# A change to a kernel

A Trainium2 kernel in Tile. Each change is traced through the code before it is run; then its result is given, and at the end why.

## The inputs

From the reference program:

~~~python
D_MODEL = 1024
BATCH = 1
SEQ = 256
DEPTH = 2
HEAD_DIM = 64
Q_BLOCK = 128
MIX_W = 256
N_BRANCH = 4
SB_HEADS = 4
NSA_HEADS = 4
NSA_GATES = 3
CMP_LEN = 32
CMP_STRIDE = 16
SEL_LEN = 64
SEL_TOPK = 16
WINDOW = 512
RET_HEADS = 4
RET_CHUNK = 128
GLA_HEADS = 4
GLA_DK = 32
GLA_DV = 64
GLA_LOWRANK = 16
GLA_TAU = 16.0
GLA_CHUNK = 64
PEER_HEADS = 8
N_KEYS = 128
N_EXPERTS = N_KEYS * N_KEYS
PEER_TOPK = 16
PEER_QDIM = 256
PEER_BLOCK = 128
DN_ALPHA = (2 * DEPTH) ** 0.25
DN_BETA = (8 * DEPTH) ** -0.25
LN_EPS = 1e-5
NEG = -1e30
IN_WIDTHS = (
    MIX_W, MIX_W, MIX_W,
    NSA_HEADS * HEAD_DIM,
    HEAD_DIM, HEAD_DIM, HEAD_DIM, HEAD_DIM, HEAD_DIM, HEAD_DIM,
    NSA_HEADS * NSA_GATES,
    MIX_W, MIX_W, MIX_W, MIX_W,
    GLA_HEADS * GLA_DK, GLA_HEADS * GLA_DK,
    GLA_HEADS * GLA_DV, GLA_HEADS * GLA_DV,
    GLA_LOWRANK,
    N_BRANCH * D_MODEL,
)
IN_TOTAL = sum(IN_WIDTHS)
kernel_name = 'hybrid_sb_nsa_ret_gla_peer_deepnorm'
def setup_inputs(seed: int = 0) -> dict:
    key = jax.random.key(seed)
    ks = jax.random.split(key, 24)
    f32 = jnp.float32
    L = DEPTH
    def nrm(k, shape, scale):
        return jax.random.normal(k, shape, f32) * scale
    return {
        'x': nrm(ks[0], (BATCH, SEQ, D_MODEL), 1.0),
        'ln_in_g': 1.0 + nrm(ks[1], (D_MODEL,), 0.02),
        'ln_in_b': nrm(ks[2], (D_MODEL,), 0.02),
        'w_in': nrm(ks[3], (L, D_MODEL, IN_TOTAL), D_MODEL ** -0.5),
        'nsa_cmp_pos': nrm(ks[4], (L, CMP_LEN, HEAD_DIM), 0.1),
        'nsa_cmp_wk': nrm(ks[5], (L, CMP_LEN * HEAD_DIM, HEAD_DIM), (CMP_LEN * HEAD_DIM) ** -0.5),
        'nsa_cmp_wv': nrm(ks[6], (L, CMP_LEN * HEAD_DIM, HEAD_DIM), (CMP_LEN * HEAD_DIM) ** -0.5),
        'ret_gn_g': 1.0 + nrm(ks[7], (L, MIX_W), 0.02),
        'ret_gn_b': nrm(ks[8], (L, MIX_W), 0.02),
        'gla_w_alpha': nrm(ks[9], (L, GLA_LOWRANK, GLA_HEADS * GLA_DK), GLA_LOWRANK ** -0.5),
        'gla_b_alpha': nrm(ks[10], (L, GLA_HEADS * GLA_DK), 0.1),
        'gla_norm_g': 1.0 + nrm(ks[11], (L, GLA_HEADS * GLA_DV), 0.02),
        'w_branch': nrm(ks[12], (L, N_BRANCH, MIX_W, D_MODEL), DN_BETA * MIX_W ** -0.5),
        'w_out': nrm(ks[13], (L, D_MODEL, D_MODEL), DN_BETA * D_MODEL ** -0.5),
        'ln1_g': 1.0 + nrm(ks[14], (L, D_MODEL), 0.02),
        'ln1_b': nrm(ks[15], (L, D_MODEL), 0.02),
        'peer_wq': nrm(ks[16], (L, D_MODEL, PEER_HEADS * PEER_QDIM), D_MODEL ** -0.5),
        'peer_keys': nrm(ks[17], (L, PEER_HEADS, 2, N_KEYS, PEER_QDIM // 2), (PEER_QDIM // 2) ** -0.5),
        'peer_u': nrm(ks[18], (L, N_EXPERTS, D_MODEL), D_MODEL ** -0.5),
        'peer_v': nrm(ks[19], (L, N_EXPERTS, D_MODEL), DN_BETA * PEER_HEADS ** -0.5),
        'ln2_g': 1.0 + nrm(ks[20], (L, D_MODEL), 0.02),
        'ln2_b': nrm(ks[21], (L, D_MODEL), 0.02),
    }
def setup_inputs(seed=0):
    import zlib
    import numpy as np
    out = dict(_drawn_inputs(seed))
    spreads = {}
    factors = {'nsa_cmp_pos': 5.289,
     'ret_gn_g': 25.381,
     'ret_gn_b': 25.373,
     'gla_w_alpha': 4.853,
     'gla_b_alpha': 8.0,
     'gla_norm_g': 24.595,
     'nsa_cmp_wk': 3.246}
    for name, (base, spread) in spreads.items():
        noise = np.random.default_rng([zlib.crc32(name.encode()), seed]).standard_normal(out[name].shape)
        drawn = base * np.exp(spread * noise) if base else spread * noise
        out[name] = jnp.asarray(drawn.astype(out[name].dtype))
    for name, factor in factors.items():
        out[name] = (out[name] * factor).astype(out[name].dtype)
    return out
~~~

## The kernel

This version passes the check below. Parts that the changes do not touch are left out, as marked.

~~~python
import math
from contextlib import ExitStack, nullcontext
import numpy as np
import concourse.bass as bass
import concourse.tile as tile
from concourse import mybir
from concourse._compat import with_exitstack
F32 = mybir.dt.float32
F32R = mybir.dt.float32r
BF16 = mybir.dt.bfloat16
I32 = mybir.dt.int32
U32 = mybir.dt.uint32
# ... lines 13 to 16 left out
P = 128
S = 256
D = 1024
ND = D // P
DEPTH = 2
ALPHA = (2 * DEPTH) ** 0.25
EPS = 1e-5
NEG = -1e30
NB = 128
RUNS = [16, 8, 5, 4, 3, 2, 2, 2] + [1] * 8
# ... lines 27 to 36 stand in the diff
    COFF[_n] = (_o, _w)
    _o += _w
CWID = _o
def make_consts():
    c = np.zeros((P, CWID), np.float64)
    def put(name, a):
        o, w = COFF[name]
# ... lines 44 to 63 stand in the diff
        m = 1 << j
        ref = (t_ // (2 * m)) * 2 * m + m - 1
        upper = (t_ // m) % 2 == 1
        glat[:, j] = np.where(upper, (s_ > ref) & (s_ <= t_), (s_ > t_) & (s_ <= ref)) / 16.0
# ... lines 68 to 84 stand in the diff
    for h in range(4):
        for k in range(15):
            sel[k, h * 32 + k] = 1.0
    put("sel", sel)
    put("ones", np.ones((P, 128)))
    masks = np.zeros((P, 7, 64), np.int32)
    for j in range(7):
        m = 1 << j
        full = ((s_ // (2 * m)) == (t_ // (2 * m))) & ((s_ // m) % 2 == 0)
        masks[:, j] = full[:, (i // m) % 2 == 1]
    iota = np.tile(np.arange(128, dtype=np.float32), (P, 1))
    small = np.concatenate([np.eye(P, dtype=np.float32), iota], axis=1)
    return c.astype(np.float32), masks.reshape(P, 7 * 64), small
def lay_out(x, ln_in_g, ln_in_b, w_in, nsa_cmp_pos, nsa_cmp_wk, nsa_cmp_wv, ret_gn_g, ret_gn_b,
            gla_w_alpha, gla_b_alpha, gla_norm_g, w_branch, w_out, ln1_g, ln1_b,
            peer_wq, peer_keys, peer_u, peer_v, ln2_g, ln2_b):
    A = lambda v: np.ascontiguousarray(np.asarray(v))
    w_in = A(w_in)
    L = w_in.shape[0]
# ... lines 104 to 106 left out
    cols += r(256, 256) + r(0, 256)
    cols += r(1024, 64) + r(1088, 64) + r(1152, 64) + r(1280, 64)
    cols += r(768, 256) + r(1676, 256) + r(1420, 256) + r(2188, 256) + r(2956, 256)
    assert len(cols) == N_T * P
    cols += r(3228, 4096)
    wt = w_in[:, :, cols].reshape(L, ND, P, N_T + 32, P).transpose(0, 3, 2, 1, 4)
    c1 = r(512, 256) + r(1932, 256)
    c2 = r(2700, 256) + r(1216, 64) + r(1344, 64) + r(1408, 12) + r(3212, 16)
    wn1 = w_in[:, :, c1].reshape(L, 4, 2, P, 512).transpose(0, 1, 3, 2, 4)
# ... lines 116 to 122 stand in the diff
    wq = A(peer_wq).reshape(L, ND, P, 16, P).transpose(0, 3, 2, 1, 4)
    keys = A(peer_keys).transpose(0, 4, 1, 2, 3).reshape(L, P, 16, P)
    u = A(peer_u).reshape(L, NB, P, ND, P).transpose(0, 1, 4, 3, 2)
    v = A(peer_v).reshape(L, NB, P, D)
    consts, masks, small = make_consts()
    d = dict(
        x=A(x).reshape(S, D), ln_in_g=A(ln_in_g), ln_in_b=A(ln_in_b), wt=wt, wn1=wn1, wn2=wn2, pos=pos, wk=wk, wv=wv,
        chan=chan, walpha=A(gla_w_alpha), balpha=A(gla_b_alpha).reshape(L, 1, P),
        wbr=A(w_branch).reshape(L, 4, 2, P, D), wout=A(w_out).reshape(L, ND, P, D),
        ln1_g=A(ln1_g), ln1_b=A(ln1_b), wq=wq, keys=keys, u=u, v=v, ln2_g=A(ln2_g), ln2_b=A(ln2_b),
        consts=consts, masks=masks, small=small,
    )
    return {k: np.ascontiguousarray(a) for k, a in d.items()}
@with_exitstack
def trunk(ctx: ExitStack, tc: tile.TileContext, a: dict, out: bass.AP):
    nc = tc.nc
    L = a["wt"].shape[0]
    mm = nc.tensor.matmul
    act = nc.scalar.activation
    tt = nc.vector.tensor_tensor
    ts = nc.vector.tensor_scalar
    stt = nc.vector.scalar_tensor_tensor
    root = ctx.enter_context(tc.tile_pool(name="root", bufs=1))
    stream = ctx.enter_context(tc.tile_pool(name="stream", bufs=3))
# ... lines 147 to 149 left out
    tiny = ctx.enter_context(tc.tile_pool(name="tiny", bufs=2))
    small = root.tile([P, 256], F32, name="small")
    nc.sync.dma_start(small, a["small"])
    identr = small[:, 0:128]
# ... lines 154 to 159 left out
    xh = root.tile([P, ND, S], F32R, name="xh")
    xl = root.tile([P, ND, S], F32R, name="xl")
    def bank(name):
        return psr.tile([P, 512], F32, tag="rot", name=name)
    def abank(name):
        return psa.tile([P, 512], F32, tag="att", name=name)
    def two(name):
        return psb[0].tile([P, 2, 512], F32, tag="two", name=name)
    def split(raw, hi, lo, pool=False):
        act(hi, raw, AF.Copy)
        if pool:
            nc.gpsimd.tensor_tensor(lo, raw, hi.bitcast(F32), op=ALU.subtract)
        else:
            last_lo[0] = tt(lo, raw, hi.bitcast(F32), op=ALU.subtract)
    last_lo, last_mm, ln_end = [None], [None], [None]
    def unit(src, shape=(P, D), pool=False, where=None):
        raw = stream.tile(list(shape), F32, tag="raw", name="raw")
        nc.sync.dma_start(raw, src)
        hi = (where or stream).tile(list(shape), F32R, tag="hi", name="hi")
        lo = (where or stream).tile(list(shape), F32R, tag="lo", name="lo")
        split(raw, hi, lo, pool)
        return hi, lo
    def three(o, ah, al, bh, bl, start, stop):
# ... lines 183 to 190 stand in the diff
        v = tiny.tile(shape, F32, tag=tag + "v", name=tag + "v")
        nc.gpsimd.tensor_scalar(v, var, EPS, None, op0=ALU.add)
        nc.gpsimd.tensor_tensor(v, v, mhalf[:, :shape[1]], op=ALU.pow)
        return v
    def layer_norm(get, g_src, b_src, pool, last=None):
        g = pool.tile([P, D], F32, tag="lng", name="lng", bufs=1)
        b = pool.tile([P, D], F32, tag="lnb", name="lnb", bufs=1)
        for t_, s_ in ((g, g_src), (b, b_src)):
            nc.sync.dma_start(t_, bass.AP(tensor=s_.tensor, offset=s_.offset, ap=[[0, P], [1, D]]))
        def block(tb):
# ... lines 201 to 208 left out
            for k in range(2):
                c = slice(k * 512, k * 512 + 512)
# ... lines 211 to 231 left out
    def natural(y, parts, first, last, tbs=(0, 1)):
        for tb, half in ((0, None), (1, 0), (1, 1)):
            if tb not in tbs:
                continue
            sl = slice(tb * P, (tb + 1) * P)
            for n, (ah, al, hi, lo) in enumerate(parts):
                for h in ((0, 1) if half is None else (half,)):
                    hs = slice(h * 512, h * 512 + 512)
                    o = y[tb][h]
                    mm(o, ah[:, sl], hi[:, hs], start=first and n == 0, stop=False)
                    mm(o, ah[:, sl], lo[:, hs], start=False, stop=False)
                    mm(o, al[:, sl], hi[:, hs], start=False, stop=last and n == len(parts) - 1)
    def accumulators(es, name):
        py = es.enter_context(tc.tile_pool(name=name, bufs=1, space=PSUM, reuse_waits="tile"))
        return [[py.tile([P, 512], F32, name=f"y{tb}{h}") for h in range(2)] for tb in range(2)]
    def mixing(l):
        with ExitStack() as es:
            mg = es.enter_context(tc.tile_pool(name=f"mg{l}", bufs=1, side="right"))
            mix = mg.tile([P, ND, S], F32, name="mix")
            eb = es.enter_context(ExitStack())
# ... lines 252 to 257 stand in the diff
                    tblock(a["wt"][l, b0 + j], o[:, j * S:(j + 1) * S])
                act(dst, o[:, :n * S].rearrange("p (j t) -> p j t", j=n) if n > 1 else o[:, :S], func, scale=scale)
            def new(name, n=2):
                return at.tile([P, n, S] if n > 1 else [P, S], F32, name=name)
            v1 = at.tile([P, 2, 512], F32, name="v1")
            v2 = at.tile([P, 2, 412], F32, name="v2")
            def nchunk(src, dst, w, guard=False):
                o2 = two("o_n")
                for ks_ in ((0, 1), (2, 3)):
                    us = []
                    for k2 in ks_:
                        with tc.issue_after(ln_end[0].ins) if guard and k2 else nullcontext():
                            us.append(unit(src[l, k2], (P, 2, w)))
                    for tb in range(2):
                        sl = slice(tb * P, (tb + 1) * P)
                        o = o2[:, tb, :w]
                        for k2, (hi, lo) in zip(ks_, us):
                            for j in range(2):
                                k = 2 * k2 + j
                                mm(o, xh[:, k, sl], hi[:, j, :], start=k == 0, stop=False)
# ... lines 278 to 301 stand in the diff
            def gate_blocks(n):
                g = at.tile([P, ND, S], F32, tag="gates", name="gates", bufs=2)
                for j in range(4):
                    o = bank("o_m")
                    for i in range(2):
                        tblock(a["wt"][l, N_T + 8 * n + 2 * j + i], o[:, i * S:(i + 1) * S])
                    act(g[:, 2 * j:2 * j + 2, :], o.rearrange("p (j t) -> p j t", j=2), AF.Copy)
# ... lines 309 to 315 stand in the diff
                    o = bank("o_p")
                    for i in range(2):
                        d = 2 * dp + i
                        for c in range(2):
                            hi, lo = us[c]
                            three(o[:, i * S:(i + 1) * S], hi[:, d * P:(d + 1) * P], lo[:, d * P:(d + 1) * P],
                                  oh[:, c, :], ol[:, c, :], c == 0, c == 1)
                    ov = o.rearrange("p (j t) -> p j t", j=2)
                    g_ = gates[n][:, 2 * dp:2 * dp + 2, :]
                    m_ = mix[:, 2 * dp:2 * dp + 2, :]
                    if not first:
                        tt(m_, ov, g_, op=ALU.mult)
                    else:
                        tt(g_, ov, g_, op=ALU.mult)
                        (nc.gpsimd.tensor_tensor if n != 2 else tt)(m_, m_, g_, op=ALU.add)
                first.append(n)
            def stick_breaking():
                ob = abank("ob")
                obv = ob.rearrange("p (j t) -> p j t", j=2)
                for hb in range(2):
                    z = two("z")
                    for par in range(2):
                        rows = slice(64 * par, 64 * par + 64)
                        mm(z[:, par, 0:256], sbk[rows, hb, 0:128], sbq[rows, hb, :], start=True, stop=True)
                        mm(z[:, par, 256:384], sbk[rows, hb, 128:256], sbq[rows, hb, 128:256], start=False, stop=True, skip_group_check=True)
                    zv = z[:, :, 0:384]
                    e = tmp.tile([P, 2, 384], F32, tag="sbe", name="sbe")
                    act(e, zv, AF.Abs)
                    act(e, e, AF.Exp, scale=-1.0)
                    act(e, e, AF.Ln, bias=onec)
                    sp = tmp.tile([P, 2, 384], F32, tag="sbsp", name="sbsp")
                    stt(sp, zv, 0.0, e, op0=ALU.max, op1=ALU.add)
                    for q in (0, 256):
                        tt(sp[:, :, q:q + P], sp[:, :, q:q + P], C("sbmask")[:, None, :].to_broadcast([P, 2, P]), op=ALU.mult)
                    for par in range(2):
                        mm(z[:, par, 0:256], C("negtri"), sp[:, par, 0:256], start=False, stop=False, skip_group_check=True)
# ... lines 352 to 359 stand in the diff
                        vv = lambda sb: v1[:, sb, h * 64:(h + 1) * 64]
                        mm(obv[rows, hb, :], vv(0), w[:, par, 0:256], start=True, stop=False)
                        mm(obv[rows, hb, 128:256], vv(1), w[:, par, 256:384], start=False, stop=True)
                out_split(0, obv)
            def nsa():
                blk = []
                for src, nm in ((kc0, "bk"), (vc0, "bv")):
                    b_ = at.tile([P, 16, 15], F32, name=nm)
                    sv = src.rearrange("p (b i j) -> p b i j", b=16, i=8)
                    for j in range(2):
                        rows = slice(64 * j, 64 * j + 64)
                        for i1 in range(2):
                            tt(b_[rows, 8 * i1:8 * i1 + 8, :].rearrange("p i c -> p c i"),
                               sv[rows, i1:i1 + 15, :, j],
                               pos[rows, None, 8 * i1:8 * i1 + 8].to_broadcast([64, 15, 8]), op=ALU.add)
# ... lines 375 to 383 stand in the diff
                vc = at.tile([15, 64], F32, name="vc")
                act(vc, cv[:15, :64], AF.Copy)
                cr = abank("cr")
                mm(cr[:, :64], C("sel")[:15, :], vc, start=True, stop=True)
                vbd = at.tile([P, 2, P], F32, name="vbd")
                nc.vector.memset(vbd, 0.0)
                for h in range(4):
                    act(vbd[32 * h:32 * h + 32, h // 2, (h % 2) * 64:(h % 2) * 64 + 64], cr[32 * h:32 * h + 32, :64], AF.Copy)
                ce = two("ce")
                E, O = ce[:, 0, :], ce[:, 1, :]
                pc = at.tile([P, 2, 4, 32], F32, name="pc")
                nc.vector.memset(pc, 0.0)
                for tb in range(2):
                    for h in range(4):
                        base, hb = (h % 2) * 64, h // 2
                        rows = slice(base, base + 64)
                        bk = (E, O)[h % 2]
                        c0 = (tb * 2 + hb) * 16
                        mm(bk[:, c0:c0 + 15], nq[rows, hb, tb * P:(tb + 1) * P], kcT[rows, :], start=True, stop=True)
                cb = C("cmpb").rearrange("p (b h c) -> p b h c", b=2, h=4)
                for par, bk in enumerate((E, O)):
                    tt(pc[:, :, par::2, 0:15], bk[:, 0:64].rearrange("p (b h c) -> p b h c", b=2, h=2)[:, :, :, 0:15],
                       cb[:, :, par::2, :], op=ALU.add)
                pcv = pc.rearrange("p b h c -> p (b h) c")
                mx = tiny.tile([P, 8], F32, tag="cmx", name="cmx")
                nc.vector.tensor_reduce(mx, pcv[:, :, 0:15], axis=AX.X, op=ALU.max)
                tt(pcv[:, :, 0:15], pcv[:, :, 0:15], mx[:, :, None].to_broadcast([P, 8, 15]), op=ALU.subtract)
                act(pcv[:, :, 0:15], pcv[:, :, 0:15], AF.Exp)
                sm = tiny.tile([P, 8], F32, tag="csm", name="csm")
                nc.vector.tensor_reduce(sm, pcv[:, :, 0:15], axis=AX.X, op=ALU.add)
                nc.vector.reciprocal(sm, sm)
                smv = sm.rearrange("p (b h) -> p b h", b=2)
                tt(smv, smv, ng[:, :, 0::3], op=ALU.mult)
                tt(smv, smv, C("anyc")[:, :, None].to_broadcast([P, 2, 4]), op=ALU.mult)
                tt(pcv[:, :, 0:15], pcv[:, :, 0:15], sm[:, :, None].to_broadcast([P, 8, 15]), op=ALU.mult)
                pt = abank("cpt")
                for tb in range(2):
                    nc.tensor.transpose(pt[:, tb * P:(tb + 1) * P], pc[:, tb].rearrange("p h c -> p (h c)"), ident)
                pcT = at.tile([P, S], F32, name="pcT")
                act(pcT, pt[:, :S], AF.Copy)
                ob = abank("nob")
# ... lines 425 to 431 stand in the diff
                        w_ = (tb + 1) * P
                        sc = tmp.tile([P, 4, w_], F32, tag=f"w{2 * tb + 2}", name="nsc")
                        bk = two("nse")
                        bv_ = bk.rearrange("p r (j s) -> p r j s", j=2)
                        for par in range(2):
# ... lines 437 to 449 stand in the diff
                        for sb in range(tb + 1):
                            bk = abank("npt")
                            for h in range(4):
                                nc.tensor.transpose(bk[:, h * P:(h + 1) * P], sc[:, h, sb * P:(sb + 1) * P], ident)
                            act(pT[:, sb, :, tb * P:(tb + 1) * P], bk.rearrange("p (h t) -> p h t", h=4), AF.Copy)
                    for par in range(2):
                        vv = lambda sb: v2[:, sb, 256 + 64 * br:320 + 64 * br]
                        mm(obv[par * 64:par * 64 + 64, :, :], vv(0), pT[:, 0, par::2, :], start=False, stop=False, skip_group_check=True)
                        mm(obv[par * 64:par * 64 + 64, :, 128:256], vv(1), pT[:, 1, par::2, 128:256], start=False, stop=br == 1, skip_group_check=True)
                out_split(1, obv)
            def finish(n, og, sil_t, gi, bi):
                pt = abank("fpt")
                for tb in range(2):
                    for c in range(2):
                        nc.tensor.transpose(pt[:, (c * 2 + tb) * P:(c * 2 + tb + 1) * P], og[:, tb, c * P:(c + 1) * P], ident)
                y = tmp.tile([P, 2, S], F32, tag="fy", name="fy")
                ptv = pt.rearrange("p (c t) -> p c t", c=2)
                for c in range(2):
                    if bi is not None:
                        ts(y[:, c], ptv[:, c], chan[:, gi, c:c + 1], chan[:, bi, c:c + 1], op0=ALU.mult, op1=ALU.add)
                    else:
                        ts(y[:, c], ptv[:, c], chan[:, gi, c:c + 1], None, op0=ALU.mult)
                tt(y, y, sil_t, op=ALU.mult)
                out_split(n, y)
            def retention():
                dc = C("ret").rearrange("p (h t) -> p h t", h=4)
                o = abank("ro")
                ov = o.rearrange("p (b h d) -> p b h d", b=2, h=4)
                for hb in range(2):
                    z = two("rz")
                    for par in range(2):
                        rows = slice(64 * par, 64 * par + 64)
# ... lines 482 to 488 stand in the diff
                        mm(ov[:, 0, h, :], w[:, par, 0:128], vv(0), start=True, stop=True)
                        mm(ov[:, 1, h, :], w[:, par, 128:256], vv(0), start=True, stop=False)
                        mm(ov[:, 1, h, :], w[:, par, 256:384], vv(1), start=False, stop=True)
                og = tmp.tile([P, 2, 4, 64], F32, tag="og", name="og")
                act(og, ov, AF.Copy)
                ogv = og.rearrange("p b h d -> p (b h) d")
                st = tiny.tile([P, 8, 6], F32, tag="rst", name="rst")
                mv = tiny.tile([P, 8, 2], F32, tag="rmv", name="rmv")
# ... lines 497 to 500 left out
                tt(ogv, ogv, mv[:, :, 0:1].to_broadcast([P, 8, 64]), op=ALU.subtract)
                tt(ogv, ogv, rs[:, :, None].to_broadcast([P, 8, 64]), op=ALU.mult)
                return lambda: finish(2, og.rearrange("p b h d -> p b (h d)"), silr, 0, 1)
            def gla():
                x0 = abank("ga")
                for tb in range(2):
                    sl = slice(tb * P, (tb + 1) * P)
                    mm(x0[:, sl], lrT[:, sl], wal, start=True, stop=False)
                    mm(x0[:, sl], C("ones")[:1, :], bal, start=False, stop=True)
# ... lines 510 to 517 left out
                for tb in range(2):
                    sl = slice(tb * P, (tb + 1) * P)
# ... lines 520 to 547 left out
                for hp in range(2):
                    hs = (2 * hp, 2 * hp + 1)
                    for tb in range(2):
                        sl = slice(tb * P, (tb + 1) * P)
# ... lines 552 to 566 left out
                    for tb in range(2):
                        place(big, 64 * tb, tb, hs, 6)
                    act(atto[:, 2 * hp:2 * hp + 2, :], big[:, :, P:2 * P], AF.Copy)
                o = abank("go")
                ov = o.rearrange("p (b h d) -> p b h d", b=2, h=4)
                for h in range(4):
                    vv = lambda sb: v2[:, sb, h * 64:(h + 1) * 64]
                    mm(ov[:, 0, h, :], atts[0][:, h, :], vv(0), start=True, stop=True)
                    mm(ov[:, 1, h, :], atts[1][:, h, :], vv(1), start=True, stop=False)
                    mm(ov[:, 1, h, :], atto[:, h, :], vv(0), start=False, stop=True)
                sq = tmp.tile([P, 8, 64], F32, tag="w2", name="gsq")
                act(sq, o.rearrange("p (g d) -> p g d", g=8), AF.Square)
                ms = tiny.tile([P, 8], F32, tag="gms", name="gms")
                nc.vector.tensor_reduce(ms, sq, axis=AX.X, op=ALU.add)
                ts(ms, ms, 1.0 / 64, None, op0=ALU.mult)
                rs = rsqrt_eps(ms, [P, 8], "gn")
                og = tmp.tile([P, 2, 4, 64], F32, tag="og", name="og2")
                tt(og.rearrange("p b h d -> p (b h) d"), o.rearrange("p (g d) -> p g d", g=8),
                   rs[:, :, None].to_broadcast([P, 8, 64]), op=ALU.mult)
                return lambda: finish(3, og.rearrange("p b h d -> p b (h d)"), silg, 2, None)
# ... lines 587 to 626 stand in the diff
            for nm, src, r0 in (("kc0", kv, 0), ("vc0", kv, 64), ("ks", kk, 0), ("kw", kk, 64)):
                t_ = new(nm, 1)
                for q in (0, 64):
                    nc.sync.dma_start(t_[q:q + 64, :], src[r0:r0 + 64, :])
                halves[nm] = t_
# ... lines 632 to 642 stand in the diff
                merge(m)
            merge(2)
            eb.close()
            mg2 = es.enter_context(tc.tile_pool(name=f"mg2{l}", bufs=1, reuse_waits="tile"))
            mh = mg2.tile([P, ND, S], F32R, name="mh")
            ml = mg2.tile([P, ND, S], F32R, name="ml")
# ... lines 649 to 657 stand in the diff
                ln(tb)
    def experts(l, last):
        with ExitStack() as es:
            ep = es.enter_context(tc.tile_pool(name=f"ep{l}", bufs=1, reuse_waits="tile"))
            eb = es.enter_context(ExitStack())
            bp0 = eb.enter_context(tc.tile_pool(name=f"bp{l}", bufs=1, side="right", reuse_waits="tile"))
            B0 = bp0.tile([P, NB // 2, S], F32, name="B0")
            i1T = ep.tile([P, S], BF16, name="i1T")
            i2T = ep.tile([P, S], BF16, name="i2T")
            gT = ep.tile([P, 3, S], BF16, name="gT")
            Q = NB // 4
            def expert_act(e2, B, pool):
                o = bank("o_u")
                for i in range(2):
                    tblock(a["u"][l, 2 * e2 + i], o[:, i * S:(i + 1) * S], pool and i == 1)
                j = e2 % Q
                act(B[:, 2 * j:2 * j + 2, :], o.rearrange("p (j t) -> p j t", j=2), AF.Gelu)
            with ExitStack() as es2:
                kp = es2.enter_context(tc.tile_pool(name=f"kp{l}", bufs=1, reuse_waits="tile"))
# ... lines 677 to 679 left out
                def advance(budget):
                    with tc.issue_after(last_lo[0].ins):
# ... lines 682 to 685 left out
                def top16(v_, i_, s_, n, tag):
                    def first():
                        nc.vector.max(v_[:, 0:8], s_)
                        nc.vector.max_index(i_[:, 0:8], v_[:, 0:8], s_)
                    def second():
                        s2 = kp.tile([P, n], F32, tag=tag, name=tag, bufs=2)
                        nc.vector.match_replace(s2, v_[:, 0:8], s_, -3e38)
                        nc.vector.max(v_[:, 8:16], s2)
                        nc.vector.max_index(i_[:, 8:16], v_[:, 8:16], s2)
                    return [(0.4 if n > 64 else 0.25, first), (0.6 if n > 64 else 0.35, second)]
                for g in range(4):
                    kt = kp.tile([P, 4, P], F32, tag="kt", name="kt", bufs=2)
                    nc.sync.dma_start(kt, a["keys"][l, :, 4 * g:4 * g + 4, :])
                    sb_ = [abank("s0"), abank("s1")]
                    for jp in range(2):
# ... lines 701 to 714 stand in the diff
                        for j in range(4):
                            h, p_ = (4 * g + j) // 2, j % 2
                            steps += top16(tv[:, tb, h, p_, :], ti[:, tb, h, p_, :], sc[:, j, :], P, "s2")
                tf = kp.tile([P, 2, 8, 2, 16], F32, name="tf")
                tfv = tf.rearrange("p b h s k -> p (b h) s k")
                tvv = tv.rearrange("p b h s k -> p (b h) s k")
                df = kp.tile([P, 16, 2, 16], F32, name="df")
                cv = kp.tile([P, 16, NCAND], F32, name="cv")
                bv = kp.tile([P, 16, 16], F32, name="bv")
                bp = kp.tile([P, 16, 16], U32, name="bp")
                mx = kp.tile([P, 16], F32, name="mx")
                full = lambda n: kp.tile([P, 16, 16], F32, name=n)
                pos, rank, f1, f2 = full("bpf"), full("rank"), full("f1"), full("f2")
                def prep():
                    nc.vector.tensor_copy(tf, ti)
                    tt(df[:, :, :, 1:16], tfv[:, :, :, 1:16], tfv[:, :, :, 0:15], op=ALU.subtract)
                def cand(dst, src, o, a0, na, nb_):
                    return lambda: tt(dst[:, :, o:o + na * nb_].rearrange("p g (i j) -> p g i j", i=na),
                                      src[:, :, 0, a0:a0 + na, None].to_broadcast([P, 16, na, nb_]),
                                      src[:, :, 1, None, 0:nb_].to_broadcast([P, 16, na, nb_]), op=ALU.add)
# ... lines 735 to 789 left out
                e2 = 0
# ... lines 791 to 799 left out
            ep2 = es.enter_context(tc.tile_pool(name=f"ep2{l}", bufs=1, reuse_waits="tile"))
# ... lines 801 to 847 left out
            vq = es.enter_context(tc.tile_pool(name=f"vq{l}", bufs=4, side="right", reuse_waits="tile"))
# ... lines 849 to 855 left out
        for tb in range(2):
            nc.sync.dma_start(xin[:, tb, :], a["x"][tb * P:(tb + 1) * P, :])
        ln0 = layer_norm(lambda tb, k: xin[:, tb, k * 512:(k + 1) * 512], a["ln_in_g"], a["ln_in_b"], p0)
        for tb in range(2):
# ... lines 860 to 876 left out
~~~

## The check

Each version is built for the chip and then run in the instruction-level simulator with its race detector on. The run must end, and the outputs must be finite and agree with the reference within bounds. A version can fail by a data race, a semaphore race, a deadlock, NaN or inf, wrong values, a read of memory that it has not written, or a refusal by the build. The simulator fills memory that was never written with NaN and refuses most reads of bytes that still belong to an earlier tile. Tile gives a tile its slot at its first write; tiles of one tag take their slots in the order in which the code first writes them, while other ready work may be reordered; a deadlock over slots is found when the kernel is built.

## Change 1, to the kernel above

~~~diff
--- before.py
+++ after.py
@@ -27,10 +27,13 @@
 NCAND = sum(RUNS)
 N_T = 18
 _parts = [
-    ("ident", 128), ("sbmask", 128), ("sbbias", 384), ("negtri", 128), ("negones", 128),
-    ("ret", 4 * 384), ("glat", 9 * 128), ("nsab", 4 * 256), ("cmpb", 2 * 4 * 15), ("anyc", 2),
-    ("sel", 128), ("ones", 128),
+    ("glat", 9 * 128), ("ones", 128),
+    ("sbmask", 128), ("sbbias", 128), ("negtri", 128), ("negones", 128),
+    ("nd", 256), ("cmpb", 2 * 4 * 15), ("anyc", 2), ("sel", 128),
+    ("ret", 4 * 256),
 ]
+GROUPS = {"a": ("glat", "ones"), "b": ("sbmask", "sbbias", "negtri", "negones"),
+          "c": ("nd", "cmpb", "anyc", "sel"), "d": ("ret",)}
 COFF = {}
 _o = 0
 for _n, _w in _parts:
@@ -44,20 +47,17 @@
         c[: a.shape[0], o:o + w] = a.reshape(a.shape[0], w)
     i = np.arange(P)
     s_, t_ = i[:, None], i[None, :]
-    put("ident", np.eye(P))
     strict = (s_ < t_).astype(np.float64)
     put("sbmask", strict)
-    b = np.where(strict > 0, 0.0, NEG)
-    put("sbbias", np.concatenate([b, np.zeros((P, P)), b], axis=1))
+    put("sbbias", np.where(strict > 0, 0.0, NEG))
     put("negtri", -(s_ >= t_).astype(np.float64))
     put("negones", -np.ones((P, P)))
-    ret = np.zeros((P, 4, 384))
+    ret = np.zeros((P, 4, 256))
     for h in range(4):
         lg = math.log1p(-(2.0 ** (-5.0 - h)))
         dg = np.where(t_ >= s_, np.exp(lg * np.maximum(t_ - s_, 0)), 0.0) * 0.125
         ret[:, h, :128] = dg
-        ret[:, h, 128:256] = np.exp(lg * (t_ + 128 - s_)) * 0.125
-        ret[:, h, 256:] = dg
+        ret[:, h, 128:] = np.exp(lg * (t_ + 128 - s_)) * 0.125
     put("ret", ret)
     glat = np.zeros((P, 9, P))
     for j in range(7):
@@ -68,17 +68,14 @@
     glat[:, 7] = (s_ > t_) / 16.0
     glat[:, 8] = (s_ <= t_) / 16.0
     put("glat", glat)
-    nsab = np.zeros((P, 4, 256))
     cmpb = np.zeros((P, 2, 4, 15))
     for h in range(4):
         sl = 2.0 ** (-8.0 * (h + 1) / 4)
-        t = i[:, None] + 128
-        s = np.arange(256)[None, :]
-        nsab[:, h] = np.where(s <= t, -sl * (t - s), NEG)
         for tb in range(2):
             dc = (i[:, None] + 128 * tb) - (np.arange(15)[None, :] * 16 + 31)
             cmpb[:, tb, h] = np.where(dc >= 0, -sl * dc, NEG)
-    put("nsab", nsab)
+    ts_ = np.arange(256)[None, :] - (i[:, None] + 128)
+    put("nd", np.where(ts_ <= 0, ts_, 1e2 * NEG))
     put("cmpb", cmpb)
     put("anyc", np.stack([(i >= 31), np.ones(P)], axis=1).astype(np.float64))
     sel = np.zeros((15, 128))
@@ -116,7 +113,6 @@
     wn2 = w_in[:, :, c2].reshape(L, 4, 2, P, 412).transpose(0, 1, 3, 2, 4)
     pos = A(nsa_cmp_pos).reshape(L, 16, 2, 64).transpose(0, 2, 3, 1).reshape(L, P, 16)
     wk = A(nsa_cmp_wk).reshape(L, 16, P, 64).transpose(0, 2, 1, 3)
-    wk = np.concatenate([wk, wk], axis=3)
     wv = A(nsa_cmp_wv).reshape(L, 16, P, 64).transpose(0, 2, 1, 3)
     chan = np.stack([A(ret_gn_g).reshape(L, 2, P), A(ret_gn_b).reshape(L, 2, P),
                      A(gla_norm_g).reshape(L, 2, P)], axis=1).transpose(0, 3, 1, 2)
@@ -183,8 +179,13 @@
         mm(o, ah, bh, start=start, stop=False)
         mm(o, ah, bl, start=False, stop=False)
         return mm(o, al, bh, start=False, stop=stop)
-    def tblock(src, o, pool=False):
+    def tblock(src, o, pool=False, fresh=False):
         hi, lo = unit(src, (P, ND, P), pool)
+        if fresh:
+            for n, (w, x_) in enumerate(((hi, xh), (lo, xh), (hi, xl))):
+                for k in range(ND):
+                    last_mm[0] = mm(o, w[:, k, :], x_[:, k, :], start=n == 0 and k == 0, stop=n == 2 and k == ND - 1)
+            return
         for k in range(ND):
             last_mm[0] = three(o, hi[:, k, :], lo[:, k, :], xh[:, k, :], xl[:, k, :], k == 0, k == ND - 1)
     def rsqrt_eps(var, shape, tag):
@@ -252,6 +253,8 @@
             psb[0] = eb.enter_context(tc.tile_pool(name=f"psb{l}", bufs=2, space=PSUM, reuse_waits="tile"))
             at = eb.enter_context(tc.tile_pool(name=f"at{l}", bufs=1, reuse_waits="tile"))
             tmp = eb.enter_context(tc.tile_pool(name=f"tmp{l}", bufs=1, reuse_waits="tile"))
+            last_exp = [None]
+            tc.keep_in_program_order(nc.scalar.preload_act_table_set("natural_log_exp_and_others"))
             def proj_pair(b0, n, dst, scale=1.0, func=AF.Copy):
                 o = bank("o_t")
                 for j in range(n):
@@ -278,24 +281,19 @@
                                 mm(o, xh[:, k, sl], lo[:, j, :], start=False, stop=False)
                                 mm(o, xl[:, k, sl], hi[:, j, :], start=False, stop=k == ND - 1)
                 act(dst, o2[:, :, :w], AF.Copy)
-            def silu_pair(b0, nm):
-                o = bank("o_g")
-                for j in range(2):
-                    tblock(a["wt"][l, b0 + j], o[:, j * S:(j + 1) * S])
+            def silu(raw):
                 sg = tmp.tile([P, 2, S], F32, tag="sg", name="sg")
-                ov = o.rearrange("p (j t) -> p j t", j=2)
-                act(sg, ov, AF.Sigmoid)
-                t_ = new(nm)
-                tt(t_, ov, sg, op=ALU.mult)
-                return t_
+                with tc.issue_after(last_exp[0].ins):
+                    act(sg, raw, AF.Sigmoid)
+                nc.gpsimd.tensor_tensor(raw, raw, sg, op=ALU.mult)
             def proj(b0, n, nm, scale=1.0):
                 t_ = new(nm, n)
                 proj_pair(b0, n, t_, scale)
                 return t_
             oT = {}
             def out_split(n, src):
-                hi = at.tile([P, 2, S], F32R, tag="oh", name="oh", bufs=2)
-                lo = at.tile([P, 2, S], F32R, tag="ol", name="ol", bufs=2)
+                hi = at.tile([P, 2, S], F32R, tag="oh", name="oh", bufs=4)
+                lo = at.tile([P, 2, S], F32R, tag="ol", name="ol", bufs=4)
                 split(src, hi, lo)
                 oT[n] = (hi, lo)
             gates = {}
@@ -309,7 +307,8 @@
                 gates[n] = g
             first = []
             def merge(n):
-                act(gates[n], gates[n], AF.Sigmoid)
+                with tc.issue_after(last_exp[0].ins):
+                    act(gates[n], gates[n], AF.Sigmoid)
                 us = [unit(a["wbr"][l, n, c]) for c in range(2)]
                 oh, ol = oT[n]
                 for dp in range(4):
@@ -352,8 +351,11 @@
                         mm(z[:, par, 128:256], C("negones"), sp[:, par, 256:384], start=False, stop=False, skip_group_check=True)
                         mm(z[:, par, 256:384], C("negtri"), sp[:, par, 256:384], start=False, stop=True, skip_group_check=True)
                     w = e
-                    tt(w, zv, C("sbbias")[:, None, :].to_broadcast([P, 2, 384]), op=ALU.add)
-                    act(w, w, AF.Exp)
+                    for q in (0, 256):
+                        tt(w[:, :, q:q + P], z[:, :, q:q + P], C("sbbias")[:, None, :].to_broadcast([P, 2, P]), op=ALU.add)
+                    act(w[:, :, P:2 * P], z[:, :, P:2 * P], AF.Exp)
+                    wd = w.rearrange("p r (j t) -> p r j t", j=3)[:, :, 0::2, :]
+                    act(wd, wd, AF.Exp)
                     for par in range(2):
                         rows = slice(64 * par, 64 * par + 64)
                         h = 2 * hb + par
@@ -375,9 +377,10 @@
                     blk.append(b_)
                 ck = abank("ck")
                 for i in range(16):
-                    mm(ck[:, :15], wk[:, i, :], blk[0][:, i, :], start=i == 0, stop=i == 15)
+                    mm(ck[:64, :15], wk[:, i, :], blk[0][:, i, :], start=i == 0, stop=i == 15)
                 kcT = at.tile([P, 15], F32, name="kcT")
-                act(kcT, ck[:, :15], AF.Copy)
+                act(kcT[:64, :], ck[:64, :15], AF.Copy)
+                nc.sync.dma_start(kcT[64:, :], kcT[:64, :])
                 cv = abank("cv")
                 for i in range(16):
                     mm(cv[:15, :64], blk[1][:, i, :], wv[:, i, :], start=i == 0, stop=i == 15)
@@ -425,7 +428,7 @@
                 obv = ob.rearrange("p (j t) -> p j t", j=2)
                 for hb in range(2):
                     mm(obv[:, hb, :], vbd[:, hb, :], pcT, start=hb == 0, stop=False, skip_group_check=True)
-                nb = C("nsab").rearrange("p (h s) -> p h s", h=4)
+                nd = C("nd")
                 for br, kT in enumerate((ks, kw)):
                     pT = tmp.tile([P, 2, 4, S], F32, tag="w8", name="npT")
                     for tb in range(2):
@@ -437,13 +440,13 @@
                             rows = slice(par * 64, par * 64 + 64)
                             for hb in range(2):
                                 mm(bv_[:, par, hb, 0:w_], nq[rows, hb, tb * P:(tb + 1) * P], kT[rows, 0:w_], start=True, stop=True)
-                        for par in range(2):
-                            tt(sc[:, par::2, :], bv_[:, par, :, 0:w_], nb[:, par::2, 256 - w_:], op=ALU.add)
+                        for h in range(4):
+                            stt(sc[:, h, :], nd[:, 256 - w_:], 2.0 ** (-2.0 * (h + 1)), bv_[:, h % 2, h // 2, 0:w_], op0=ALU.mult, op1=ALU.add)
                         mx = tiny.tile([P, 4], F32, tag="nmx", name="nmx")
                         nc.vector.tensor_reduce(mx, sc, axis=AX.X, op=ALU.max, negate=True)
                         sm = tiny.tile([P, 4], F32, tag="nsm", name="nsm")
                         for h in range(4):
-                            act(sc[:, h, :], sc[:, h, :], AF.Exp, bias=mx[:, h:h + 1], accum_out=sm[:, h:h + 1])
+                            last_exp[0] = act(sc[:, h, :], sc[:, h, :], AF.Exp, bias=mx[:, h:h + 1], accum_out=sm[:, h:h + 1])
                         nc.vector.reciprocal(sm, sm)
                         tt(sm, sm, ng[:, tb, br + 1::3], op=ALU.mult)
                         tt(sc, sc, sm[:, :, None].to_broadcast([P, 4, w_]), op=ALU.mult)
@@ -482,7 +485,9 @@
                         mm(z[:, par, 0:256], rk[rows, hb, 0:128], rq[rows, hb, :], start=True, stop=True)
                         mm(z[:, par, 256:384], rk[rows, hb, 128:256], rq[rows, hb, 128:256], start=True, stop=True)
                     w = tmp.tile([P, 2, 384], F32, tag="sbe", name="rw")
-                    tt(w, z[:, :, 0:384], dc[:, 2 * hb:2 * hb + 2, :], op=ALU.mult)
+                    hs = slice(2 * hb, 2 * hb + 2)
+                    tt(w[:, :, 0:256], z[:, :, 0:256], dc[:, hs, :], op=ALU.mult)
+                    tt(w[:, :, 256:384], z[:, :, 256:384], dc[:, hs, 0:128], op=ALU.mult)
                     for par in range(2):
                         h = 2 * hb + par
                         vv = lambda sb: v1[:, sb, 256 + h * 64:256 + (h + 1) * 64]
@@ -587,40 +592,48 @@
             nchunk(a["wn2"], v2, 412, True)
             gk = proj(0, 1, "gk")
             gq = proj(1, 1, "gq", 32 ** -0.5)
-            cs = at.tile([P, CWID], F32, name="cs")
-            nc.sync.dma_start(cs, a["consts"])
+            cst = {}
+            def load_consts(k):
+                o = COFF[GROUPS[k][0]][0]
+                w = sum(COFF[n][1] for n in GROUPS[k])
+                t_ = at.tile([P, w], F32, name="cs" + k)
+                nc.sync.dma_start(t_, a["consts"][:, o:o + w])
+                for n in GROUPS[k]:
+                    cst[n] = t_[:, COFF[n][0] - o:COFF[n][0] - o + COFF[n][1]]
+            C = lambda n: cst[n]
+            ident = identr
+            load_consts("a")
+            wal = at.tile([16, P], F32, name="wal")
+            nc.sync.dma_start(wal, a["walpha"][l])
+            bal = at.tile([1, P], F32, name="bal")
+            nc.sync.dma_start(bal, a["balpha"][l])
             masks = at.tile([P, 7, 64], I32, name="masks")
             nc.sync.dma_start(masks, a["masks"].rearrange("p (j t) -> p j t", j=7))
-            C = lambda n: cs[:, COFF[n][0]:COFF[n][0] + COFF[n][1]]
-            ident = C("ident")
-            wk = tmp.tile([P, 16, P], F32, tag="w8", name="wk")
+            chan = at.tile([P, 3, 2], F32, name="chan")
+            nc.sync.dma_start(chan, a["chan"][l])
+            lrT = at.tile([16, S], F32, name="lrT")
+            pl = abank("pl")
+            for tb in range(2):
+                nc.tensor.transpose(pl[:16, tb * P:(tb + 1) * P], v2[:, tb, 396:412], identr)
+            act(lrT, pl[:16, :S], AF.Copy)
+            ng = at.tile([P, 2, 12], F32, name="ng")
+            act(ng, v2[:, :, 384:396], AF.Exp, scale=-1.0)
+            ts(ng, ng, 1.0, None, op0=ALU.add)
+            nc.vector.reciprocal(ng, ng)
+            end = gla()
+            sbk = proj(2, 2, "sbk")
+            sbq = proj(4, 2, "sbq", 0.125)
+            load_consts("b")
+            nchunk(a["wn1"], v1, 512)
+            stick_breaking()
+            end_gla = end
+            load_consts("c")
+            wk = tmp.tile([P, 16, 64], F32, tag="w8", name="wk")
             nc.sync.dma_start(wk, a["wk"][l])
             wv = at.tile([P, 16, 64], F32, name="wv")
             nc.sync.dma_start(wv, a["wv"][l])
             pos = at.tile([P, 16], F32, name="pos")
             nc.sync.dma_start(pos, a["pos"][l])
-            chan = at.tile([P, 3, 2], F32, name="chan")
-            nc.sync.dma_start(chan, a["chan"][l])
-            wal = at.tile([16, P], F32, name="wal")
-            nc.sync.dma_start(wal, a["walpha"][l])
-            bal = at.tile([1, P], F32, name="bal")
-            nc.sync.dma_start(bal, a["balpha"][l])
-            lrT = at.tile([16, S], F32, name="lrT")
-            pl = abank("pl")
-            for tb in range(2):
-                nc.tensor.transpose(pl[:16, tb * P:(tb + 1) * P], v2[:, tb, 396:412], identr)
-            act(lrT, pl[:16, :S], AF.Copy)
-            silg = silu_pair(16, "gr")
-            silr = silu_pair(14, "rg")
-            ng = at.tile([P, 2, 12], F32, name="ng")
-            act(ng, v2[:, :, 384:396], AF.Sigmoid)
-            end = gla()
-            sbk = proj(2, 2, "sbk")
-            sbq = proj(4, 2, "sbq", 0.125)
-            with tc.issue_after(last_mm[0].ins):
-                end()
-            nchunk(a["wn1"], v1, 512)
-            stick_breaking()
             kv = proj(6, 1, "kv")
             kk = proj(7, 1, "kk")
             halves = {}
@@ -632,11 +645,17 @@
             kc0, vc0, ks, kw = (halves[n] for n in ("kc0", "vc0", "ks", "kw"))
             nq = proj(8, 2, "nq", 0.125)
             nsa()
+            load_consts("d")
             rk = proj(10, 2, "rk")
             rq = proj(12, 2, "rq")
+            silg = proj(16, 2, "gr")
+            silr = proj(14, 2, "rg")
             end = retention()
+            silu(silg)
+            silu(silr)
             gate_blocks(3)
             with tc.issue_after(last_mm[0].ins):
+                end_gla()
                 end()
             for n, m in ((0, 3), (1, 0), (2, 1)):
                 gate_blocks(n)
@@ -649,9 +668,9 @@
             for k in range(4):
                 split(mix[:, 2 * k:2 * k + 2, :], mh[:, 2 * k:2 * k + 2, :], ml[:, 2 * k:2 * k + 2, :])
             y = accumulators(es, f"pyo{l}")
-            wo = es.enter_context(tc.tile_pool(name=f"wo{l}", bufs=ND - 3, reuse_waits="tile"))
+            wo = es.enter_context(tc.tile_pool(name=f"wo{l}", bufs=ND - 1, reuse_waits="tile"))
             ln = layer_norm(residual(y), a["ln1_g"][l], a["ln1_b"][l], mg2)
-            us = [unit(a["wout"][l, k], where=None if k < 3 else wo) for k in range(ND)]
+            us = [unit(a["wout"][l, k], where=None if k < 1 else wo) for k in range(ND)]
             parts = [(mh[:, k, :], ml[:, k, :], *us[k]) for k in range(ND)]
             for tb in range(2):
                 natural(y, parts, True, True, (tb,))
@@ -701,14 +720,16 @@
                         o = bank("o_q")
                         for i in range(2):
                             with tc.issue_after(ln_end[0].ins) if g == 0 and (jp or i) else nullcontext():
-                                tblock(a["wq"][l, 4 * g + 2 * jp + i], o[:, i * S:(i + 1) * S], i == 1 and g > 0)
+                                tblock(a["wq"][l, 4 * g + 2 * jp + i], o[:, i * S:(i + 1) * S], i == 1 and g > 0, g + jp + i == 0)
                             advance(1.3)
                         q = kp.tile([P, 2, S], F32, tag="q", name="q", bufs=2)
                         act(q, o.rearrange("p (j t) -> p j t", j=2), AF.Copy)
-                        for i in range(2):
-                            j = 2 * jp + i
+                        if jp == 0:
+                            q0 = q
+                    with tc.issue_after(last_mm[0].ins):
+                        for j in range(4):
                             for tb in range(2):
-                                mm(sb_[tb][:, j * P:(j + 1) * P], q[:, i, tb * P:(tb + 1) * P], kt[:, j, :], start=True, stop=True)
+                                mm(sb_[tb][:, j * P:(j + 1) * P], (q0, q)[j // 2][:, j % 2, tb * P:(tb + 1) * P], kt[:, j, :], start=True, stop=True)
                     for tb in range(2):
                         sc = kp.tile([P, 4, P], F32, tag="sc", name="sc", bufs=8)
                         act(sc, sb_[tb].rearrange("p (j n) -> p j n", j=4), AF.Copy)
~~~

### Trace

1. The diff in order.
 - `_parts`/`GROUPS`: `ident` dropped, `sbbias` 384 to 128, `nsab` replaced by `nd` 256, `ret` 4×384 to 4×256, parts regrouped.
 - `make_consts`: matching fills. `lay_out`: `wk` no longer doubled.
 - `tblock`: a `fresh` matmul order.
 - `mixing`: `last_exp`, a table preload, `silu` replacing `silu_pair`, tags `oh`/`ol` at 4 slots.
 - `merge`: sigmoid issued after `last_exp`.
 - `stick_breaking`: bias added on two column blocks, exp of the middle straight from PSUM.
 - `nsa`: 64-row `ck`, a DMA into `kcT[64:]`, bias by `stt`, `last_exp` set.
 - `retention`: the multiply in two parts.
 - Main body: constants loaded in four tiles, sigmoid of `ng` from exp, the GLA finish deferred as `end_gla`.
 - `wo` 5 to 7 slots; PEER scores gathered after both pairs.

2. Constant offsets. Group a is columns 0 to 1280, b 1280 to 1792, c 1792 to 2298 (256+120+2+128), d 2298 to 3322. Each group is contiguous in `_parts`, so `a["consts"][:, o:o + w]` and the subtraction of `o` give the right slices. Printed uses: `ones` in gla after "a"; `sbmask`, `negtri`, `negones`, `sbbias` after "b"; `sel`, `cmpb`, `anyc`, `nd` after "c"; `ret` after "d". Most of gla's body is left out, so its other names cannot be read. `ident = identr` is the identity in `small`, loaded at the start.

3. Does `fresh` keep the sum? It runs 24 matmuls: hi·xh, lo·xh, hi·xl over k 0 to 7; start only at n=0, k=0, stop only at n=2, k=7. Those are the same three products as `three`. Only g=jp=i=0 is fresh, and the i=1 half starts after that half has closed, so the clearing of bits over the bank that the Trainium skill's PSUM page describes harms no open group.

4. `stick_breaking`: are all 384 columns of `w` written before use? `tt` covers 0:128 and 256:384, the first `act` covers 128:256 from `z`, where the old bias was 0, and `wd` picks j=0 and 2 for exp. Each column gets one exp. `w` is `e`, whose last earlier reader is `stt`; Tile orders that write. ScalarE and VectorE both read `z`; Tile's bank tracking serialises them within the tile.

5. `nsa` bias. Old: -sl(t-s), with sl = 2^(-2(h+1)). New: `nd` = s-t times `2.0 ** (-2.0 * (h + 1))`. Equal. Masked entries are -1e32 times 2^-2 down to 2^-8, that is -2.5e31 to -3.9e29: finite, and exp gives 0 after the row maximum. For tb=0, `nd[:, 128:]` gives s'-i. Head h reads `bv_[:, h % 2, h // 2]`, matching the old `par::2`. `stt` has one PSUM input, which VectorE allows.

6. `kcT`: matmul `ck[:64, :15]` uses 64 stationary columns from the `[P,16,64]` `wk`. The `act` writes rows 0:64 and the DMA copies SBUF to SBUF into rows 64:128. Readers with base 64 see a Tile-tracked DMA write. The host `wk` is now 64 wide and so is the tile; shapes agree.

7. `retention`: columns 0:256 use `dc[:, hs, :]` (diagonal, then cross), and 256:384 use `dc[:, hs, 0:128]`, the diagonal again. This matches the old third block.

8. `ng` = 1/(1+exp(-x)) is sigmoid. `silu` multiplies on GpSimd with SBUF operands only, the raw projection first leaving PSUM through `act` Copy. `last_exp[0]` is set in `nsa()`, which runs before both `silu` calls and every `merge`. `silg` and `silr` are closure names, resolved when the lambdas are made or called, after they are assigned.

9. Tag `oh`/`ol`: writes come in order 0 (stick), 1 (nsa), 3 (`end_gla`), 2 (`end`): four tiles, four slots, no slot wait within a layer. Space: constants fall from 4986×4 = 19944 to 3322×4 = 13288 bytes, while `oh`/`ol` grow by 2×2×2048 = 8192. The net is about +1.5 KB; the total cannot be formed because of the left-out lines. `wo` grows by 2×2×4096 = 16 KB, after `eb.close()` has freed the much larger `at` and `tmp`.

10. Tag `og` in `tmp`, `bufs=1`: gla writes `og2`, and its last reader is the transposes in `end_gla()`. Retention's `act(og, ov, AF.Copy)` stands earlier in the code and needs that slot. Is this a deadlock?
 The chain: og write, release of `og2`, transposes of `finish(3)`, then by `issue_after` the last matmul of `gate_blocks(3)`. That function uses `rot` banks, stream units and a `gates` slot; none of these reads retention's `og`.
 The transposes need an `att` bank while `ro` holds one. `nsa` keeps `nob` alive while filling `npt`, so at least two `att` slots exist, and `nob` is released by `out_split(1, obv)`. So `fpt` of `finish(3)` gets the other bank, `og2` is then released, `og` is written, `ro` is freed and the second `fpt` follows.
 First-write order in every tag matches code order: `og2`, `og`; `ro`, `fpt`, `fpt`; `fy`, `fy`. The graph has no cycle, provided that ready ScalarE work passes the blocked `act(og, …)`, which Tile's reordering allows. The old `oh` with two slots needed exactly that: the third `out_split` (nsa) waited for readers in `merge(3)`, written after `gate_blocks(0)`.

11. Do the `issue_after` edges close a loop? The sigmoid edges point back to an exp in `nsa`, which depends on nothing after it. `merge(3)` needs `oT[3]` from `end_gla`, called before it; `merge(2)` needs `oT[2]` from `end`. The preload stands at the start of mixing and has no data operand shown; its builder behaviour is not visible.

12. PEER scores: `q` has two slots, `q0` for jp=0 and `q` for jp=1, both held until the eight matmuls. The next g's first `q` waits for those, which wait only on the previous `last_mm`. `(q0, q)[j // 2][:, j % 2]` gives the old pairing. `s0` and `s1` are the two `att` banks, as earlier.

13. `wo`: k=0 sits in `stream`, k=1 to 7 fill seven slots of each tag once, so no slot is needed twice while `parts` are alive.

14. Weighing: no printed line gives a wrong value, an unwritten read or an unordered access. The riskiest new access is retention's write of the single-slot `og` while `og2` waits for `end_gla()`. It is closed by `gate_blocks(3)` and the `finish(3)` transposes not depending on that write, with a second `att` bank free. Residual risk lies in a scheduler deadlock there, the unseen gla names and the space total. The forecast is that the version passes.

Verdict before the run: it passes the check (chance of passing: 75 in 100).

### Result

The version passed the check.

## Why change 1 passed

A near version deadlocked:

~~~text
DeadlockException: Deadlock detected!
Tile oh_1714 (needed by I-1716, InstActivation from kernel.py::165) is waiting for a slot of tag 'oh' (without tag= or offset=, a tile's tag is its name) of pool 'at0' (bufs=2); all of that tag's slots are held by oh_1138, oh_771.
Tile fy_1723 (needed by I-1724, InstTensorScalarPtr from kernel.py::472) is waiting for a slot of tag 'fy' (without tag= or offset=, a tile's tag is its name) of pool 'tmp0' (bufs=1); all of that tag's slots are held by fy_1710.
[cut]
~~~

From that version to this one:

~~~diff
--- before.py
+++ after.py
@@ -293,6 +293,6 @@
             oT = {}
             def out_split(n, src):
-                hi = at.tile([P, 2, S], F32R, tag="oh", name="oh", bufs=2)
-                lo = at.tile([P, 2, S], F32R, tag="ol", name="ol", bufs=2)
+                hi = at.tile([P, 2, S], F32R, tag="oh", name="oh", bufs=4)
+                lo = at.tile([P, 2, S], F32R, tag="ol", name="ol", bufs=4)
                 split(src, hi, lo)
                 oT[n] = (hi, lo)
~~~

The easiest place to break is `tag="oh"`. Deferring the GLA finish to `end_gla()` changes the order in which branch outputs are first written to 0, 1, 3, 2, while the loop `for n, m in ((0, 3), (1, 0), (2, 1))` still merges 3 first. Slots 0 and 1 are freed only by the matmuls of `merge(0)` and `merge(1)`, both later. `bufs=4` gives each of the four outputs its own slot.

The near version had `bufs=2`. Its message shows `oh_1714` waiting on `oh_771` and `oh_1138`: by code order, branch 3 waiting on branches 0 and 1. `merge(3)` needs that tile. `merge(0)`, which would free one, likely cannot run first because its `o_p` banks of tag `rot` are first written after those of `merge(3)`; the cut message does not show that link. `fy_1723` waits on `fy_1710`, likely the input of the blocked split.

The rule is Tile's slot order within a tag, together with this code's merge order. The kernel before the change also had two slots, but finished GLA before `stick_breaking()`: order 3, 0, 1, 2, so the first slot belonged to the first merge. Three slots look sufficient by count; not run.

On a chip. No chip run of this version is shown, and a pass in the simulator leaves that open.

The trace in hindsight. Step 9 decided it: "order 0 (stick), 1 (nsa), 3 (`end_gla`), 2 (`end`): four tiles, four slots" is right, and the byte sums recount to 19944, 13288 and 8192. It did not follow what fewer slots would do.

Step 14 put the greatest risk on `og`; the near run shows `oh` to be a real one.

Step 12 is false in "which wait only on the previous `last_mm`": the score matmuls also read both `q` tiles and `kt`, and need the `s0` and `s1` banks. None of these closes a cycle. Step 8 is wrong in "made or called": gla's lambda is made at `end = gla()`, before `silg = proj(16, 2, "gr")`, and is safe only because `silg` is looked up when `end_gla()` is called.

Steps 2, 9 and 14 leave gla names or space to left-out lines, and step 10 infers the `att` slots. The pass settles names, space and the `og` deadlock for this build.

To carry over. When a change defers a producer whose outputs share one slotted tag, list the new first-write order beside the order in which consumers free the slots. If the first consumer's tile comes after as many longer-lived tiles as there are slots, check for a deadlock.
